# A change to a kernel

A Trainium2 kernel in Tile. Each change is traced through the code before it is run; then its result is given, and at the end why.

## The inputs

From the reference program:

~~~python
D_MODEL = 2048
BATCH = 1
SEQ = 512
DEPTH = 1
D_MIX = D_MODEL
NSA_HEADS = 16
NSA_KV_GROUPS = 4
NSA_REP = NSA_HEADS // NSA_KV_GROUPS
HEAD_DIM = 64
NSA_WIDTH = NSA_HEADS * HEAD_DIM
GMLP_WIDTH = D_MIX - NSA_WIDTH
GMLP_GROUPS = 8
GMLP_GROUP_DIM = GMLP_WIDTH // GMLP_GROUPS
GMLP_CHUNK = 128
CMP_BLOCK = 32
CMP_STRIDE = 16
CMP_HIDDEN = 256
SEL_BLOCK = 64
SEL_TOPK = 16
WINDOW = 512
Q_BLOCK = 128
N_BRANCH = 3
Q_COLS = NSA_WIDTH
KV_COLS = NSA_KV_GROUPS * HEAD_DIM
GATE_COLS = NSA_HEADS * N_BRANCH
IN_COLS = Q_COLS + 6 * KV_COLS + GATE_COLS + 2 * GMLP_WIDTH
D_FF = 5632
CONV_WIDTH = 3
NORM_EPS = 1e-6
LN_EPS = 1e-5
NEG_BIG = -1e30
SEL_BIG = 1e9
kernel_name = "hybrid_nsa_gmlp_convffn"
_drawn_inputs = setup_inputs
def setup_inputs(seed: int = 0) -> dict:
    key = jax.random.key(seed)
    ks = jax.random.split(key, 18)
    f32 = jnp.float32
    nrm = lambda k, shape, s: jax.random.normal(k, shape, f32) * s
    return {
        "x": nrm(ks[0], (BATCH, SEQ, D_MODEL), 1.0),
        "attn_norm_w": 1.0 + nrm(ks[1], (D_MODEL,), 0.02),
        "w_in": nrm(ks[2], (D_MODEL, IN_COLS), D_MODEL ** -0.5),
        "q_norm_w": 1.0 + nrm(ks[3], (HEAD_DIM,), 0.02),
        "k_norm_w": 1.0 + nrm(ks[4], (N_BRANCH, HEAD_DIM), 0.02),
        "cmp_pos": nrm(ks[5], (2, CMP_BLOCK, HEAD_DIM), 0.1),
        "cmp_w1": nrm(ks[6], (2, CMP_BLOCK * HEAD_DIM, CMP_HIDDEN), (CMP_BLOCK * HEAD_DIM) ** -0.5),
        "cmp_w2": nrm(ks[7], (2, CMP_HIDDEN, HEAD_DIM), CMP_HIDDEN ** -0.5),
        "gmlp_ln_w": 1.0 + nrm(ks[8], (GMLP_WIDTH,), 0.02),
        "gmlp_ln_b": nrm(ks[9], (GMLP_WIDTH,), 0.02),
        "spatial_w": nrm(ks[10], (GMLP_GROUPS, GMLP_CHUNK, GMLP_CHUNK), 0.5 * GMLP_CHUNK ** -0.5),
        "spatial_b": 1.0 + nrm(ks[11], (GMLP_GROUPS, GMLP_CHUNK), 0.1),
        "w_out": nrm(ks[12], (D_MIX, D_MODEL), D_MIX ** -0.5),
        "ffn_norm_w": 1.0 + nrm(ks[13], (D_MODEL,), 0.02),
        "w_up": nrm(ks[14], (D_MODEL, 2 * D_FF), D_MODEL ** -0.5),
        "conv_w": nrm(ks[15], (CONV_WIDTH, 2 * D_FF), CONV_WIDTH ** -0.5),
        "conv_b": nrm(ks[16], (2 * D_FF,), 0.02),
        "w_down": nrm(ks[17], (D_FF, D_MODEL), D_FF ** -0.5),
    }
def setup_inputs(seed=0):
    import zlib
    import numpy as np
    out = dict(_drawn_inputs(seed))
    spreads = {}
    factors = {'attn_norm_w': 4.316,
     'q_norm_w': 8.0,
     'k_norm_w': 8.0,
     'gmlp_ln_w': 8.0,
     'gmlp_ln_b': 8.0,
     'ffn_norm_w': 4.065,
     'conv_b': 4.262}
    for name, (base, spread) in spreads.items():
        noise = np.random.default_rng([zlib.crc32(name.encode()), seed]).standard_normal(out[name].shape)
        drawn = base * np.exp(spread * noise) if base else spread * noise
        out[name] = jnp.asarray(drawn.astype(out[name].dtype))
    for name, factor in factors.items():
        out[name] = (out[name] * factor).astype(out[name].dtype)
    return out
~~~

## The kernel

This version passes the check below. Parts that the changes do not touch are left out, as marked.

~~~python
from contextlib import ExitStack
import numpy as np
import concourse.bass as bass
import concourse.tile as tile
from concourse import mybir
from concourse.masks import make_identity
from concourse._compat import with_exitstack
F32 = mybir.dt.float32
F32R = mybir.dt.float32r
I32 = mybir.dt.int32
AF = mybir.ActivationFunctionType
ALU = mybir.AluOpType
PSUM = bass.MemoryType.PSUM
DRAM = bass.MemoryType.DRAM
P = 128
T = 512
D = 2048
KT = D // P
NH, NG, R, DH = 16, 4, 4, 64
NCMP, CS, CB = 31, 16, 32
FF = 5632
FT = FF // P
NEG = -1e34
FLOOR = -1e31
SLOPES = np.power(2.0, -8.0 * np.arange(1, NH + 1) / NH).astype(np.float32)
S1, S2, S3 = 368, 320, 384
FILL = (1, 4, 2, 1)
CHUNKS = (12, 12, 10, 10)
@with_exitstack
def layer(ctx: ExitStack, tc: tile.TileContext, xT, xtok, anw, fnw, w_kc, w_zv, w_zu, w_s1, w_s2, w_s3,
          w_q, cw1, cw2, cpos, qnw, knw, lnw, lnb, spw, spb, woa, wob, wu, wd, cv, dtab, ctab, out):
    nc = tc.nc
    V, A, G, TE = nc.vector, nc.scalar, nc.gpsimd, nc.tensor
    def pool(name, bufs=1, side=None, **kw):
        return tc.tile_pool(name=name, bufs=bufs, side=side, reuse_waits="tile", **kw)
    const = ctx.enter_context(pool("const"))
    ctx_b = ExitStack()
    ctx_g = ExitStack()
    acst = ctx_b.enter_context(pool("acst", side="right"))
    ident = const.tile([P, P], F32, name="ident")
    make_identity(nc, ident)
    ones = const.tile([P, 1], F32, name="ones")
    V.memset(ones, 1.0)
    anw_s = acst.tile([P, KT], F32, name="anw_s")
    nc.sync.dma_start(anw_s, anw)
    warm = const.tile([P, 1], F32, name="warm")
    A.activation(warm, ones, AF.Gelu_apprx_tanh)
    fnw_s = const.tile([P, KT], F32, name="fnw_s")
    G.dma_start(fnw_s, fnw)
    cv_s = const.tile([P, 2 * FT, 4], F32, name="cv_s")
    G.dma_start(cv_s, cv)
    qnw_s = acst.tile([P, NH, DH], F32, name="qnw_s")
# ... lines 53 to 55 left out
    dist = acst.tile([P, T], F32, name="dist")
    G.dma_start(dist, dtab)
    cdist = acst.tile([P, 4, 32], F32, name="cdist")
    G.dma_start(cdist, ctab)
    knw_s = acst.tile([P, 3, DH], F32, name="knw_s")
    for i in range(3):
        G.dma_start(knw_s[:, i], knw[i:i + 1].to_broadcast([P, DH]))
    cpos_s = acst.tile([P, 2, 16], F32, name="cpos_s")
    G.dma_start(cpos_s, cpos)
    gates = acst.tile([P, 4, 48], F32, name="gates")
    rstd = const.tile([P, 4], F32, name="rstd")
    rrow = const.tile([P, T], F32, name="rrow")
    small = ctx.enter_context(pool("small", 2))
    def rsqrt(dst, x):
        n = x.free_size() if hasattr(x, "free_size") else x.shape[-1]
        t = small.tile([P, 32], F32, tag="nt", name="nt")[:, :n]
        ti = small.tile([P, 32], I32, tag="nti", name="nti")[:, :n]
        y = small.tile([P, 32], F32, tag="ny", name="ny")[:, :n]
        V.tensor_scalar(ti, x.bitcast(I32), 1, None, op0=ALU.logical_shift_right)
        V.tensor_scalar(y.bitcast(I32), ti, -1.0, float(0x5F3759DF), op0=ALU.mult, op1=ALU.add)
        for i in range(3):
            V.tensor_tensor(t, x, y, op=ALU.mult)
            V.tensor_tensor(t, t, y, op=ALU.mult)
            V.tensor_scalar(t, t, -0.5, 1.5, op0=ALU.mult, op1=ALU.add)
            V.tensor_tensor(y if i < 2 else dst, y, t, op=ALU.mult)
    def mean_rsqrt(dst, ss, n, eps):
        m = small.tile([P, 32], F32, tag="nm", name="nm")[:, :ss.shape[-1]]
        V.tensor_scalar(m, ss, 1.0 / n, eps, op0=ALU.mult, op1=ALU.add)
        rsqrt(dst, m)
    wraw = ctx.enter_context(pool("wraw", 3))
    wsp = ctx.enter_context(pool("wsp", 3))
    chunks = []
    for j in range(8):
# ... lines 89 to 121 left out
    def load_next(parts=1):
        if len(raws) < len(chunks):
            ap, n = chunks[len(raws)]
            t = wraw.tile([P, 1024], F32, tag="wraw", name="wraw")[:, :n]
            for i in range(parts):
                s = slice(n * i // parts, n * (i + 1) // parts)
                nc.sync.dma_start(t[:, s], ap[:, s])
            raws.append((t, n))
    def split_part(t, n, hi, lo, j, parts, eng):
        s = slice(n * j // parts, n * (j + 1) // parts)
        A.copy(hi[:, s], t[:, s])
        eng.tensor_tensor(lo[:, s], t[:, s], hi[:, s].bitcast(F32), op=ALU.subtract)
    def split_next(parts=0):
        i = len(splits)
        if i < len(chunks):
# ... lines 137 to 139 left out
            hi = wsp.tile([P, 1024], F32R, tag="whi", name="whi")[:, :n]
            lo = wsp.tile([P, 1024], F32R, tag="wlo", name="wlo")[:, :n]
            if not parts:
                parts = 2 if i == 0 else 1
                for j in range(parts):
                    split_part(t, n, hi, lo, j, parts, V)
            splits.append((hi, lo))
            return t, n, hi, lo
    def next_w():
        i = st["i"]
        st["i"] += 1
        while len(splits) < min(i + 2, len(chunks)):
            split_next()
        return splits[i]
    pend = []
    def later(n, fn, *a):
        pend.append([n, fn, a])
    def tick():
        for e in list(pend):
            e[0] -= 1
            if e[0] <= 0:
                pend.remove(e)
                e[1](*e[2])
    def mm3(o, ah, al, bh, bl, start, stop):
        TE.matmul(o, ah, bh, start=start, stop=False)
        TE.matmul(o, ah, bl, start=False, stop=False)
        TE.matmul(o, al, bh, start=False, stop=stop)
    def panel_fm(banks, hs, nk, hook=None):
        for j in range(nk // 2):
            hi, lo = next_w()
            for c in range(4):
                for k in range(2):
                    kt = 2 * j + k
                    w = slice(k * 512 + c * 128, k * 512 + c * 128 + 128)
                    mm3(banks[c], hi[:, w], lo[:, w], hs[kt][0], hs[kt][1], kt == 0, kt == nk - 1)
            if hook:
                hook(j)
            tick()
    def panel_tm(banks, hs, n, hook=None):
        for j in range(8):
            hi, lo = next_w()
            for t in range(4):
                s = slice(t * 128, t * 128 + 128)
                for k in range(2):
                    kt = 2 * j + k
                    w = slice(k * n, k * n + n)
                    o = banks[t][:, :n]
                    TE.matmul(o, hs[kt][0][:, s], hi[:, w], start=kt == 0, stop=False)
                    TE.matmul(o, hs[kt][0][:, s], lo[:, w], start=False, stop=False)
                    TE.matmul(o, hs[kt][1][:, s], hi[:, w], start=False, stop=kt == 15)
            if hook:
                hook(j)
            tick()
    def split(dh, dl, x, eng=None):
        A.copy(dh, x)
        (eng or V).tensor_tensor(dl, x, dh.bitcast(F32), op=ALU.subtract)
    KC = [acst.tile([P, P], F32R, name=f"kc{i}") for i in range(2)]
    VC = acst.tile([32, NG, P], F32R, name="vc")
    dram = ctx.enter_context(pool("dram", space=DRAM))
    QD = [dram.tile([P, R * T], F32R, name=f"qd{g}") for g in range(NG)]
    KD = [dram.tile([P, NG, 4, 2, P], F32R, name=f"kd{i}") for i in range(2)]
    VD = [dram.tile([P, 1024], F32R, name=f"vd{g}") for g in range(NG)]
    AD = [dram.tile([P, 4, 4, P], F32R, name=f"ad{g}") for g in range(NG)]
    with pool("h") as hp, \
            pool("pan", space=PSUM) as pan, \
            pool("mis", 4, space=PSUM) as mis:
        def newpanel():
            return [pan.tile([P, T], F32, tag=f"pb{i}", name=f"pb{i}") for i in range(4)]
        def row_bcast():
            b = pan.tile([P, T], F32, tag="pb0", name="rowb")
            for t in range(4):
                TE.transpose(b[:, t * 128:(t + 1) * 128], rstd[:, t:t + 1].to_broadcast([P, P]), ident)
            A.copy(rrow, b)
        H = []
        for k in range(KT):
            H.append((hp.tile([P, T], F32R, name=f"hh{k}"), hp.tile([P, T], F32R, name=f"hl{k}")))
        gm = ExitStack()
        gm1 = gm.enter_context(pool("gm1"))
        v_s = gm1.tile([P, 4, 1024], F32, name="v_s")
        vsum = gm1.tile([P, 2, 4], F32, name="vsum")
        with pool("cmp") as cp, pool("xin", 3) as xin:
            banks = [mis.tile([P, T], F32, tag="misc", name=f"kv{i}") for i in range(4)]
            ssq = cp.tile([P, 4, 2], F32, name="ssq")
            def load_x(j):
                x2 = xin.tile([P, 2, T], F32, tag="x2", name="x2")
                for k in range(2):
                    nc.sync.dma_start(x2[:, k], xT[j, :, k * T:(k + 1) * T])
                    if j == 0 and k == 0:
                        load_next(2)
                if j == 0:
                    load_next()
                for k in range(2):
                    kt = 2 * j + k
                    A.activation(H[kt][0], x2[:, k], AF.Copy, scale=anw_s[:, kt:kt + 1])
                    V.scalar_tensor_tensor(H[kt][1], x2[:, k], anw_s[:, kt:kt + 1], H[kt][0].bitcast(F32),
                                           op0=ALU.mult, op1=ALU.subtract)
            def sumsq(i):
                t, hf = divmod(i, 2)
                xt = xin.tile([P, 1024], F32, tag="x2", name="xt")
                G.dma_start(xt, xtok[t * 128:(t + 1) * 128, hf * 1024:(hf + 1) * 1024])
                A.activation(xt, xt, AF.Square, accum_out=ssq[:, t, hf:hf + 1])
            load_x(0)
            load_x(1)
            def hook(j):
                if j + 2 < 8:
                    load_x(j + 2)
                if j == 0:
                    sumsq(7)
                if j < 7:
                    sumsq(j)
                if j == 7:
                    s4 = small.tile([P, 4], F32, name="s4")
                    V.tensor_tensor(s4, ssq[:, :, 0], ssq[:, :, 1], op=ALU.add)
                    mean_rsqrt(rstd, s4, D, 1e-6)
                    later(1, row_bcast)
            panel_fm(banks, H, KT, hook)
            BLK = [None, None]
            z = cp.tile([P, 16 * NG], F32, name="z")
            V.memset(z, 0.0)
            def blocks(v, banks):
                bh = cp.tile([P, 16, NG, 32], F32R, tag="bh", name="bh", bufs=2)
                bl = cp.tile([P, 16, NG, 32], F32R, tag="bl", name="bl", bufs=2)
                for b in (bh, bl):
                    V.tensor_copy(b[:, :, :, 31], z.rearrange("p (a b) -> p a b", a=16))
                for f in range(2):
                    raw = cp.tile([P, T], F32, tag="raw", name="raw", bufs=2)
                    V.tensor_tensor(raw, banks[2 * v + f], rrow, op=ALU.mult)
                    for gp in range(2):
                        g = 2 * f + gp
                        rg = cp.tile([P, T], F32, tag="rg", name="rg", bufs=2)
# ... lines 270 to 273 left out
                        bt = cp.tile([P, 2, 8, 31], F32, tag="bt", name="bt")
                        for i in range(2):
                            V.tensor_tensor(bt[:, i], rv[:, :, i:i + NCMP, 0],
                                            cpos_s[:, v, 8 * i:8 * i + 8].rearrange("p (l o) -> p l o", o=1)
                                            .to_broadcast([P, 8, NCMP]), op=ALU.add)
                        bt = bt.rearrange("p i l n -> p (i l) n")
                        A.copy(bh[:, :, g, :31], bt)
                        V.tensor_tensor(bl[:, :, g, :31], bt, bh[:, :, g, :31].bitcast(F32), op=ALU.subtract)
                BLK[v] = bh, bl
            for v in range(2):
                later(1 + v, blocks, v, banks)
            def compress(v):
                bh, bl = BLK[v]
                o = mis.tile([P, T], F32, tag="misc", name="co")[:, :256]
                for j in range(4):
                    hi, lo = next_w()
                    for k in range(4):
                        l2 = 4 * j + k
                        w = slice(k * 256, k * 256 + 256)
                        ah = bh[:, l2].rearrange("p g n -> p (g n)")
                        al = bl[:, l2].rearrange("p g n -> p (g n)")
                        TE.matmul(o, ah, hi[:, w], start=l2 == 0, stop=False)
                        TE.matmul(o, ah, lo[:, w], start=False, stop=False)
                        TE.matmul(o, al, hi[:, w], start=False, stop=l2 == 15)
                ge = cp.tile([P, 256], F32, tag="ge", name="ge", bufs=2)
                A.activation(ge, o, AF.Gelu_apprx_tanh)
                w2 = cp.tile([P, 2, DH], F32, tag="w2", name="w2")
                G.dma_start(w2, cw2[v].rearrange("p (k d) -> p k d", k=2))
                w2h = cp.tile([P, 2, DH], F32R, tag="w2h", name="w2h", bufs=2)
                w2l = cp.tile([P, 2, DH], F32R, tag="w2l", name="w2l", bufs=2)
                split(w2h, w2l, w2)
                later(1, compress2, v, ge, w2h, w2l)
            def compress2(v, ge, w2h, w2l):
                tb = mis.tile([P, T], F32, tag="misc", name="ct")
                for k in range(2):
                    TE.transpose(tb[:, k * 128:(k + 1) * 128], ge[:, k * 128:(k + 1) * 128], ident)
                gh = cp.tile([P, 256], F32R, tag="gh", name="gh")
                gl = cp.tile([P, 256], F32R, tag="gl", name="gl")
                split(gh, gl, tb[:, :256])
                later(1, compress3, v, gh, gl, w2h, w2l)
            def compress3(v, gh, gl, w2h, w2l):
                o2 = mis.tile([P, T], F32, tag="misc", name="co2")[:, :DH]
                for k in range(2):
                    s = slice(k * 128, k * 128 + 128)
                    TE.matmul(o2, gh[:, s], w2h[:, k], start=k == 0, stop=False)
                    TE.matmul(o2, gh[:, s], w2l[:, k], start=False, stop=False)
                    TE.matmul(o2, gl[:, s], w2h[:, k], start=False, stop=k == 1)
                if v == 0:
                    cs = small.tile([P, 1], F32, name="cs")
                    sq = cp.tile([P, DH], F32, tag="sq", name="sq")
                    A.activation(sq, o2, AF.Square, accum_out=cs)
                    cr = small.tile([P, 1], F32, name="cr")
                    mean_rsqrt(cr, cs, DH, 1e-6)
                    kd = cp.tile([P, 2, DH], F32, tag="kd", name="kd")
                    for i in range(2):
                        V.scalar_tensor_tensor(kd[:, i], o2, cr, knw_s[:, 0], op0=ALU.mult, op1=ALU.mult)
                    later(1, compress4, kd)
                else:
                    vt = cp.tile([P, P], F32R, tag="vt", name="vt")
                    split(vt[:, :DH], vt[:, DH:], o2)
                    for g in range(NG):
                        A.copy(VC[:, g], vt[g * 32:(g + 1) * 32].bitcast(F32))
            def compress4(kd):
                tk = mis.tile([P, T], F32, tag="misc", name="ctk")[:, :P]
                TE.transpose(tk, kd.rearrange("p a d -> p (a d)"), ident)
                split(KC[0], KC[1], tk)
            for p in range(2):
                banks = newpanel()
                panel_tm(banks, H, 512, lambda j: compress(p) if j == (5, 1)[p] else None)
                for t in range(4):
                    A.activation(v_s[:, t, p * 512:(p + 1) * 512], banks[t], AF.Gelu_apprx_tanh,
                                 scale=rstd[:, t:t + 1], accum_out=vsum[:, p, t:t + 1])
        bp = ctx_g.enter_context(pool("b", side="right"))
        BB = [[bp.tile([P, T], F32R, name=f"bb{f}_{i}") for i in range(2)] for f in range(8)]
        with pool("ln") as gp:
            lnw_s = gp.tile([P, 1024], F32, name="lnw_s")
            G.dma_start(lnw_s, lnw.to_broadcast([P, 1024]))
            lnb_s = gp.tile([P, 1024], F32, name="lnb_s")
            G.dma_start(lnb_s, lnb.to_broadcast([P, 1024]))
            mu = gp.tile([P, 4], F32, name="mu")
            nmu = gp.tile([P, 4], F32, name="nmu")
            vss = gp.tile([P, 4], F32, name="vss")
            vr = gp.tile([P, 4], F32, name="vr")
            V.tensor_tensor(mu, vsum[:, 0], vsum[:, 1], op=ALU.add)
            V.tensor_scalar(nmu, mu, -1.0 / 1024, None, op0=ALU.mult)
            V.tensor_scalar(mu, mu, 1.0 / 1024, None, op0=ALU.mult)
            for t in range(4):
                jk = gp.tile([P, 1024], F32, tag="jk", name="jk")
                A.activation(jk, v_s[:, t], AF.Square, bias=nmu[:, t:t + 1], accum_out=vss[:, t:t + 1])
            mean_rsqrt(vr, vss, 1024, 1e-5)
            for t in range(4):
                V.tensor_scalar(v_s[:, t], v_s[:, t], mu[:, t:t + 1], vr[:, t:t + 1], op0=ALU.subtract,
                                op1=ALU.mult)
                V.tensor_tensor(v_s[:, t], v_s[:, t], lnw_s, op=ALU.mult)
                V.tensor_tensor(v_s[:, t], v_s[:, t], lnb_s, op=ALU.add)
        with pool("gm2") as gp:
            spb_s = gp.tile([P, 8, P], F32, name="spb_s")
            G.dma_start(spb_s.rearrange("p g t -> p (g t)"), spb.to_broadcast([P, 1024]))
            wth = gp.tile([P, 8, P], F32R, name="wth")
            wtl = gp.tile([P, 8, P], F32R, name="wtl")
            for i in range(2):
                gs = slice(4 * i, 4 * i + 4)
                wt = gp.tile([P, 4, P], F32, tag="wt", name="wt")
# ... lines 377 to 380 left out
            vmix = gp.tile([P, 8, T], F32, name="vmix")
            def mix(g):
                vh = gp.tile([P, 4, P], F32R, tag="vh", name="vh", bufs=2)
                vl = gp.tile([P, 4, P], F32R, tag="vl", name="vl", bufs=2)
                split(vh, vl, v_s[:, :, g * 128:(g + 1) * 128])
                o = mis.tile([P, T], F32, tag="misc", name="mo")
                for n in range(4):
                    mm3(o[:, n * 128:(n + 1) * 128], vh[:, n], vl[:, n], wth[:, g], wtl[:, g], True, True)
                V.tensor_tensor(vmix[:, g].rearrange("p (n t) -> p n t", n=4), o.rearrange("p (n t) -> p n t", n=4),
                                spb_s[:, g:g + 1].to_broadcast([P, 4, P]), op=ALU.add)
            for p in range(2):
                banks = newpanel()
                def hook(j):
                    if p == 0 and j >= 4:
                        mix(2 * (j - 4))
                        mix(2 * (j - 4) + 1)
                panel_fm(banks, H, KT, hook)
                for c in range(4):
                    f = 4 * p + c
                    u = gp.tile([P, T], F32, tag="u", name="u", bufs=2)
# ... lines 401 to 405 left out
        def heads_norm(y, n, w):
            x, sq = y[:, :, 1], y[:, :, 0]
            ss = small.tile([P, 32], F32, tag="hss", name="hss")[:, :n]
            V.tensor_tensor(sq, x, x, op=ALU.mult)
            V.tensor_reduce(ss, sq, axis=mybir.AxisListType.X, op=ALU.add)
            r = small.tile([P, 32], F32, tag="hr", name="hr")[:, :n]
            mean_rsqrt(r, ss, DH, 1e-6)
            V.tensor_tensor(x, x, r.rearrange("p (n o) -> p n o", o=1).to_broadcast([P, n, DH]), op=ALU.mult)
            V.tensor_tensor(x, x, w, op=ALU.mult)
        def evac(tk, banks, n):
            ys = []
            for t in range(4):
                y = tk.tile([P, n, 2, DH], F32, tag="y", name="y", bufs=4)
                A.activation(y[:, :, 1], banks[t][:, :n * DH].rearrange("p (h d) -> p h d", d=DH), AF.Copy,
                             scale=rstd[:, t:t + 1])
                ys.append(y)
            return ys
        with pool("tokq") as tk:
            QT = [tk.tile([P, 4, T], F32R, name=f"qt{g}") for g in range(NG)]
            def queries(q, t, p):
                heads_norm(q, 8, qnw_s[:, p * 8:p * 8 + 8])
                A.copy(q[:, :, 0].bitcast(F32R), q[:, :, 1])
                V.tensor_tensor(q[:, :, 1], q[:, :, 1], q[:, :, 0], op=ALU.subtract)
            def queries_t(q, t, p):
                for gl in range(2):
                    o = mis.tile([P, T], F32, tag="misc", name="qo")
                    for r in range(R):
                        TE.transpose(o[:, r * 128:(r + 1) * 128], q[:, gl * 4 + r].rearrange("p a d -> p (a d)"),
                                     ident)
                    dst = QT[2 * p + gl][:, :, t * 128:(t + 1) * 128]
                    ov = o.rearrange("p (r c) -> p r c", r=R)
                    if gl:
                        A.copy(dst, ov)
                    else:
                        V.tensor_copy(dst, ov)
            def qsave(g):
                nc.sync.dma_start(QD[g].bitcast(F32), QT[g].rearrange("p r t -> p (r t)").bitcast(F32))
            for p in range(2):
                banks = newpanel()
                panel_tm(banks, H, 512)
                for t, y in enumerate(evac(tk, banks, 8)):
                    later(t + 1, queries, y, t, p)
                    later(t + 3, queries_t, y, t, p)
                for i in range(2):
                    later(7 + i, qsave, 2 * p + i)
            banks = newpanel()
            panel_tm(banks, H, S1)
        grp0 = ctx_g.enter_context(pool("grp0", side="right"))
        def group_tiles(pl):
            return (pl.tile([P, R, T], F32R, tag="qt", name="qt"),
                    [pl.tile([P, 4, 2, P], F32R, tag=f"k{i}", name=f"k{i}") for i in range(2)],
                    pl.tile([P, 4, 2, P], F32R, tag="vt", name="vt"))
        def load_q(g, t):
            G.dma_start(t[0].rearrange("p r t -> p (r t)"), QD[g])
        def load_k(g, t):
            for i in range(2):
                G.dma_start(t[1][i], KD[i][:, g])
        def load_v(g, t):
            G.dma_start(t[2].rearrange("p k b c -> p (k b c)"), VD[g])
        first = group_tiles(grp0)
        with pool("tok") as tk:
            VT = tk.tile([P, NG, 4, 2, P], F32R, name="vt")
            def vsplit(t, src, g0, n, br):
                dst = VT[:, g0:g0 + n, t, br]
                s = src.rearrange("p (g d) -> p g d", d=DH)
                A.activation(dst[:, :, :DH], s, AF.Copy, scale=rstd[:, t:t + 1])
                V.scalar_tensor_tensor(dst[:, :, DH:], s, rstd[:, t:t + 1], dst[:, :, :DH].bitcast(F32),
                                       op0=ALU.mult, op1=ALU.subtract)
            def keys(kd, t, br):
                heads_norm(kd, NG, knw_s[:, 1 + br:2 + br].to_broadcast([P, NG, DH]))
                A.copy(kd[:, :, 0], kd[:, :, 1])
            def keys_t(kd, t, br):
                o = mis.tile([P, T], F32, tag="misc", name="ko")
                for g in range(NG):
                    TE.transpose(o[:, g * 128:(g + 1) * 128], kd[:, g].rearrange("p a d -> p (a d)"), ident)
                kh, kl = [tk.tile([P, NG, P], F32R, tag=f"ks{i}", name=f"ks{i}", bufs=2) for i in range(2)]
                split(kh, kl, o.rearrange("p (g c) -> p g c", g=NG))
                G.dma_start(KD[0][:, :, t, br], kh)
                G.dma_start(KD[1][:, :, t, br], kl)
            for t, y in enumerate(evac(tk, banks, NG)):
                later(t + 1, keys, y, t, 0)
                later(t + 3, keys_t, y, t, 0)
            for t in range(4):
                A.activation(gates[:, t], banks[t][:, 256:304], AF.Copy, scale=rstd[:, t:t + 1])
                vsplit(t, banks[t][:, 304:368], 0, 1, 0)
            A.activation(gates, gates, AF.Tanh, scale=0.5)
            V.tensor_scalar(gates, gates, 0.5, 0.5, op0=ALU.mult, op1=ALU.add)
            banks = newpanel()
            panel_tm(banks, H, S2)
            for t, y in enumerate(evac(tk, banks, NG)):
                later(t + 1, keys, y, t, 1)
                later(t + 3, keys_t, y, t, 1)
            later(7, load_q, 0, first)
            later(7, load_k, 0, first)
            for t in range(4):
                vsplit(t, banks[t][:, 256:320], 1, 1, 0)
            banks = newpanel()
            panel_tm(banks, H, S3)
            for t in range(4):
                vsplit(t, banks[t][:, 0:128], 2, 2, 0)
                vsplit(t, banks[t][:, 128:384], 0, 4, 1)
            for g in range(NG):
                G.dma_start(VD[g], VT[:, g].rearrange("p k b c -> p (k b c)"))
                if g == 0:
                    load_v(0, first)
    res_p = ctx.enter_context(pool("res"))
    X1 = [res_p.tile([P, T], F32, name=f"x1_{f}") for f in range(KT)]
    with pool("att") as ap, pool("ps_s", 3, space=PSUM) as pss, pool("ps_t", 3, space=PSUM) as pst, \
            pool("ps_o", 1, space=PSUM) as pso, pool("ps_f", 1, space=PSUM) as psf:
        def load_group(g):
            t = group_tiles(ap if g % 2 else grp0)
            load_q(g, t)
            load_k(g, t)
            load_v(g, t)
            return t
        class Unit:
            def __init__(self, g, qb, grp):
                self.g, self.qb, self.grp = g, qb, grp
                self.nk = (qb + 1) * 128
                self.qs = slice(qb * 128, qb * 128 + 128)
            def start(self):
                qt = self.grp[0]
                self.mx = ap.tile([P, R, 4], F32, tag="mx", name="mx", bufs=2)
                self.sm = ap.tile([P, 3, R], F32, tag="sm", name="sm", bufs=2)
                self.mc = ap.tile([P, R], F32, tag="mc", name="mc", bufs=2)
                self.ps = ps = pss.tile([P, T], F32, tag="s", name="pc")[:, :128]
                for r in range(R):
                    for i in range(2):
                        TE.matmul(ps[:, r * 32:(r + 1) * 32], qt[:, r, self.qs], KC[i][:, g * 32:(g + 1) * 32],
                                  start=i == 0, stop=i == 1)
            def soft_c(self):
                g, qb, ps = self.g, self.qb, self.ps
                self.pc = pc = ap.tile([P, R, 32], F32, tag="pcs", name="pcs", bufs=2)
                for r in range(R):
                    V.tensor_tensor_reduce(out=pc[:, r], in0=ps[:, r * 32:(r + 1) * 32], in1=cdist[:, qb],
                                           scale=-float(SLOPES[g * 4 + r]), scalar=-FLOOR, op0=ALU.add, op1=ALU.min,
                                           accum_out=self.mc[:, r:r + 1])
                V.tensor_tensor(pc, self.mc.rearrange("p (r o) -> p r o", o=1).to_broadcast([P, R, 32]), pc,
                                op=ALU.subtract)
                A.activation(pc, pc, AF.Exp)
                V.tensor_reduce(self.sm[:, 0], pc, axis=mybir.AxisListType.X, op=ALU.add)
                self.pb = [ap.tile([P, R, T], F32, tag="pb", name="pb", bufs=4)[:, :, :self.nk] for _ in range(2)]
            def scores(self, r):
                qt, kt, vt = self.grp
                qb = self.qb
                self.s = []
                for b in range((qb + 2) // 2):
                    k0, k1 = 2 * b, min(2 * b + 2, qb + 1)
                    n = k1 - k0
                    s = pss.tile([P, T], F32, tag="s", name="s")[:, :n * 256]
                    for i in range(2):
                        TE.matmul(s, qt[:, r, self.qs], kt[i][:, k0:k1].rearrange("p k b c -> p (k b c)"),
                                  start=i == 0, stop=i == 1)
                    self.s.append(s.rearrange("p (k r c) -> p k r c", r=2, c=128))
            def soft(self, r):
                qb, pb = self.qb, self.pb
                nb = len(self.s)
                mx = self.mx[:, r]
                for b, sv in enumerate(self.s):
                    k0, k1 = 2 * b, min(2 * b + 2, qb + 1)
                    n = k1 - k0
                    c0 = T - self.nk + k0 * 128
                    for br in range(2):
                        V.tensor_tensor_reduce(
                            out=pb[br][:, r, k0 * 128:k1 * 128].rearrange("p (k c) -> p k c", c=128),
                            in0=sv[:, :, br], in1=dist[:, c0:c0 + n * 128].rearrange("p (k c) -> p k c", c=128),
                            scale=-float(SLOPES[self.g * 4 + r]), scalar=mx[:, 2 + br:3 + br] if b else 3e38,
                            op0=ALU.add, op1=ALU.min,
                            accum_out=mx[:, br:br + 1] if b == nb - 1 else mx[:, 2 + br:3 + br])
            def exp(self, r):
                pb, mx = self.pb, self.mx[:, r]
                for br in range(2):
                    A.activation(pb[br][:, r], pb[br][:, r], AF.Exp, bias=mx[:, br:br + 1], scale=-1.0,
                                 accum_out=self.sm[:, 1 + br, r:r + 1])
            def norm(self):
                g, qb, sm, pc = self.g, self.qb, self.sm, self.pc
# ... lines 582 to 587 left out
                for k in range(qb + 1):
                    for br in range(2):
                        t = self.pb[br][:, :, k * 128:(k + 1) * 128]
                        G.tensor_tensor(t, t, sm[:, 1 + br].rearrange("p (r o) -> p r o", o=1).to_broadcast([P, R, P]),
                                        op=ALU.mult)
                self.todo = [(32, [pc[:, r] for r in range(R)], VC[:, g])]
                for k in range(qb + 1):
                    for br in range(2):
                        self.todo.append((P, [self.pb[br][:, r, k * 128:(k + 1) * 128] for r in range(R)],
                                          self.grp[2][:, k, br]))
            def part(self, i):
                c = {3: (0, 1, 2, 3, 3), 5: (0, 1, 3, 4, 5), 7: (0, 1, 3, 5, 7), 9: (0, 1, 4, 7, 9)}[len(self.todo)]
                return range(c[i], c[i + 1])
            def flip(self, i):
                rows, srcs, vw = self.todo[i]
                pt = pst.tile([P, T], F32, tag="pt", name="pt")
                for r in range(R):
                    TE.transpose(pt[:rows, r * 128:(r + 1) * 128], srcs[r], ident)
                ph = ap.tile([P, T], F32R, tag="ph", name="ph", bufs=3)
                pl = ap.tile([P, T], F32R, tag="pl", name="pl", bufs=3)
                split(ph[:rows], pl[:rows], pt[:rows])
                self.todo[i] = rows, ph, pl, vw
            def values(self, i):
                rows, ph, pl, vw = self.todo[i]
                if i == 0:
                    self.o = pso.tile([P, T], F32, tag="o", name="o")
                TE.matmul(self.o, vw, ph[:rows], start=i == 0, stop=False)
                TE.matmul(self.o, vw, pl[:rows], start=False, stop=i == len(self.todo) - 1)
            def fold1(self):
                self.fo = ap.tile([P, T], F32, tag="fo", name="fo")
                A.copy(self.fo[64:128], self.o[64:128])
            def fold2(self):
                self.af = af = ap.tile([P, 2, P], F32, tag="af", name="af")
                ov = self.o.rearrange("p (f r c) -> p f r c", f=2, r=2)
                fv = self.fo.rearrange("p (f r c) -> p f r c", f=2, r=2)
                for r in range(2):
                    V.tensor_tensor(af[r * 64:(r + 1) * 64], ov[0:64, :, r], fv[64:128, :, r], op=ALU.add)
            def fold3(self):
                at = ap.tile([P, 4, P], F32R, tag="at", name="at", bufs=1)
                split(at[:, 0:2], at[:, 2:4], self.af)
                nc.sync.dma_start(AD[self.g][:, :, self.qb].bitcast(F32), at.bitcast(F32))
        def filler():
            for f in range(KT):
                nc.sync.dma_start(X1[f], xT[f // 2, :, (f % 2) * T:(f % 2 + 1) * T])
                bank = psf.tile([P, T], F32, tag="f", name="f")
                hi, lo = splits[st["i"]]
                st["i"] += 1
                nxt = split_next(2)
                for k in range(8):
                    if k in (1, 4):
                        split_part(*nxt, k // 4, 2, V if f == KT - 1 else G)
                    w = slice(k * 128, k * 128 + 128)
                    mm3(bank, hi[:, w], lo[:, w], BB[k][0], BB[k][1], k == 0, k == 7)
                    yield (X1[f], bank) if k == 7 else None
        fill = filler()
        def add(x):
            if x:
                V.tensor_tensor(x[0], x[1], x[0], op=ALU.add)
        def slot(u, r, n):
            cur = unit(u)
            old, part = (unit(u - 2), 3) if r == 0 else (unit(u - 1), r - 1)
            items = list(old.part(part)) if old else []
            for i in items[:2] if r != 1 else ():
                old.flip(i)
            done = unit(u - 2)
            if r == 1 and done:
                done.fold1()
            if cur:
                if r == 0:
                    cur.start()
                cur.scores(r)
            last = (cur, r - 1) if r else (unit(u - 1), 3)
            if last[0]:
                last[0].exp(last[1])
            x = None
            for _ in range(n):
                add(x)
                x = next(fill, None)
            if cur:
                if r == 0:
                    cur.soft_c()
                cur.soft(r)
            add(x)
            if r == 0 and unit(u - 1):
                unit(u - 1).norm()
# ... lines 673 to 676 left out
            if r == 1 and old:
                old.flip(0)
                return
            for i in items[2:]:
                old.flip(i)
# ... lines 682 to 685 left out
        def unit(u):
            return U[u] if 0 <= u < len(U) else None
        units = [(g, qb) for g in range(NG) for qb in range(4)]
        grps = [first] + [None] * 3
        U = []
        while len(splits) < st["i"] + 1:
            split_next()
        with tc.manual_schedule(engines={mybir.EngineType.SP, mybir.EngineType.PE, mybir.EngineType.DVE, mybir.EngineType.Activation}):
            for _ in range(8):
                add(next(fill))
            for u in range(len(units) + 2):
                if u < len(units):
                    g, qb = units[u]
                    U.append(Unit(g, qb, grps[g]))
                for r in range(R if u <= len(units) else 3):
                    slot(u, r, FILL[r] if u < 12 else FILL[r] // 2 + (r == 0))
                    if u < len(units) and qb == 1 and r == 2 and g + 1 < NG:
                        grps[g + 1] = load_group(g + 1)
            for x in fill:
                add(x)
    ctx_g.close()
    sacc = ctx.enter_context(pool("sacc")).tile([P, T], F32, name="sacc")
    with pool("ps1", 2, space=PSUM) as pan:
        def newpanel():
            return [pan.tile([P, T], F32, tag=f"pb{i}", name=f"pb{i}") for i in range(4)]
        xw = ctx.enter_context(pool("xw"))
        XW = [[xw.tile([P, T], F32R, name=f"x{i}{k}") for i in "hl"] for k in range(KT)]
        def ffn_in(k):
            xh, xl = XW[k]
            A.activation(xh, X1[k], AF.Copy, scale=fnw_s[:, k:k + 1])
            V.scalar_tensor_tensor(xl, X1[k], fnw_s[:, k:k + 1], xh.bitcast(F32), op0=ALU.mult, op1=ALU.subtract)
        with ctx_b, pool("a", side="right") as apool, pool("sq", 2) as sp:
            CAT = []
            for g in range(NG):
                t = apool.tile([P, 4, T], F32R, name=f"a{g}")
# ... lines 721 to 723 left out
            for p in range(4):
                banks = newpanel()
                panel_fm(banks, CAT, 8)
                for c in range(4):
# ... lines 728 to 731 left out
                    else:
                        sq = sp.tile([P, T], F32, tag="sq", name="sq")
# ... lines 734 to 736 left out
        with pool("g", 12) as gpool, pool("cv") as cvp:
            def rstd2(j):
                if j == 4:
                    b = pan.tile([P, T], F32, tag="pb0", name="sb")
                    for t in range(4):
                        TE.matmul(b[:, t:t + 1], sacc[:, t * 128:(t + 1) * 128], ones, start=True, stop=True)
                    mean_rsqrt(rstd, b[:, :4], D, 1e-6)
                if j == 6:
                    b = pan.tile([P, T], F32, tag="pb0", name="sb2")
                    for t in range(4):
                        TE.transpose(b[:, t * 128:(t + 1) * 128], rstd[:, t:t + 1].to_broadcast([P, P]), ident)
                    A.copy(rrow, b)
            HN = [cvp.tile([P, 2 + T], F32, name=f"hn{i}") for i in range(4)]
# ... lines 750 to 752 left out
            for ci, c in enumerate(CHUNKS):
                GT = []
                for p in range(f0 // 2, (f0 + c) // 2):
                    banks = newpanel()
                    panel_fm(banks, XW, KT, rstd2 if p == 0 else None)
                    for i in range(2):
                        f = 2 * p + i
                        y = []
                        for half in range(2):
# ... lines 762 to 764 left out
                            a = cvp.tile([P, T], F32, tag="ya", name="ya", bufs=3)
# ... lines 766 to 771 left out
                        gh = gpool.tile([P, T], F32R, tag="gh", name="gh")
                        gl = gpool.tile([P, T], F32R, tag="gl", name="gl")
# ... lines 774 to 784 left out
def _distance_tables():
    d = np.arange(128)[:, None] + 384 - np.arange(T)[None, :]
    t = np.arange(T).reshape(4, 128, 1).transpose(1, 0, 2)
    n = np.arange(32)
    c = t - (n * CS + 15.5)
    ok = (n * CS + CB - 1 <= t) & (n < NCMP)
    return np.where(d >= 0, -d, NEG).astype(np.float32), np.where(ok, -c, NEG).astype(np.float32)
def _layout(i):
    def panels(w, n):
        k, m = w.shape
        return w.reshape(k // 256, 2, P, m // n, n).transpose(3, 0, 2, 1, 4).reshape(m // n, k // 256, P, 2 * n)
# ... lines 796 to 828 left out
_INS = ["xT", "xtok", "anw", "fnw", "w_kc", "w_zv", "w_zu", "w_s1", "w_s2", "w_s3", "w_q", "cw1", "cw2", "cpos",
        "qnw", "knw", "lnw", "lnb", "spw", "spb", "woa", "wob", "wu", "wd", "cv", "dtab", "ctab"]
def build(nc, shapes):
    args = [nc.dram_tensor(f"in_{n}_dram", shapes[n], F32, kind="ExternalInput").ap() for n in _INS]
    args.append(nc.dram_tensor("out_0_dram", (KT, P, T), F32, kind="ExternalOutput").ap())
    with tile.TileContext(nc) as tc:
        layer(tc, *args)
def kernel(**inputs):
    import concourse.bacc as _bacc
    from concourse.bass_utils import run_bass_kernel_spmd as _run
    nc = _bacc.Bacc("TRN2", target_bir_lowering=False, num_devices=1)
    z = {k: np.ascontiguousarray(v) for k, v in _layout(inputs).items()}
    build(nc, {k: v.shape for k, v in z.items()})
    r = _run(nc, [{f"in_{n}_dram": z[n] for n in _INS}], core_ids=[0])
    o = r.results[0]["out_0_dram"]
    return np.ascontiguousarray(o.reshape(D, T).T).reshape(1, T, D)
~~~

## The check

Each version is built for the chip and then run in the instruction-level simulator with its race detector on. The run must end, and the outputs must be finite and agree with the reference within bounds. A version can fail by a data race, a semaphore race, a deadlock, NaN or inf, wrong values, a read of memory that it has not written, or a refusal by the build. The simulator fills memory that was never written with NaN and refuses most reads of bytes that still belong to an earlier tile. Tile gives a tile its slot at its first write; tiles of one tag take their slots in the order in which the code first writes them, while other ready work may be reordered; a deadlock over slots is found when the kernel is built. The race detector takes semaphore waits and drains, with what follows from them, as order. Queue order serves between TensorE's matmuls and transposes, except in the row-tile case below; on another engine it does not order a compute instruction's write after an earlier compute instruction's read, whatever the distance. It also counts as data races, when nothing orders them, two engines on one PSUM bank and 32-partition quadrant, reads included; two matmuls from different row tiles of one tiling mode into one bank and quadrant; and two Pool instructions in which different Q7 cores both read or both write the same 16 partitions, the cores being counted from each operand's start partition. A wait on an engine's compute instruction covers its earlier compute instructions. Most reads of SBUF or PSUM bytes last written under another tensor's name are refused, padding included.

## Change 1, to the kernel above

~~~diff
--- before.py
+++ after.py
@@ -42,7 +42,7 @@
     ones = const.tile([P, 1], F32, name="ones")
     V.memset(ones, 1.0)
     anw_s = acst.tile([P, KT], F32, name="anw_s")
-    nc.sync.dma_start(anw_s, anw)
+    G.dma_start(anw_s, anw)
     warm = const.tile([P, 1], F32, name="warm")
     A.activation(warm, ones, AF.Gelu_apprx_tanh)
     fnw_s = const.tile([P, KT], F32, name="fnw_s")
@@ -196,7 +196,7 @@
     KC = [acst.tile([P, P], F32R, name=f"kc{i}") for i in range(2)]
     VC = acst.tile([32, NG, P], F32R, name="vc")
     dram = ctx.enter_context(pool("dram", space=DRAM))
-    QD = [dram.tile([P, R * T], F32R, name=f"qd{g}") for g in range(NG)]
+    QD = [dram.tile([P, R, T], F32R, name=f"qd{g}") for g in range(NG)]
     KD = [dram.tile([P, NG, 4, 2, P], F32R, name=f"kd{i}") for i in range(2)]
     VD = [dram.tile([P, 1024], F32R, name=f"vd{g}") for g in range(NG)]
     AD = [dram.tile([P, 4, 4, P], F32R, name=f"ad{g}") for g in range(NG)]
@@ -235,7 +235,7 @@
                                            op0=ALU.mult, op1=ALU.subtract)
             def sumsq(i):
                 t, hf = divmod(i, 2)
-                xt = xin.tile([P, 1024], F32, tag="x2", name="xt")
+                xt = xin.tile([P, 1024], F32, tag="xt", name="xt", bufs=2)
                 G.dma_start(xt, xtok[t * 128:(t + 1) * 128, hf * 1024:(hf + 1) * 1024])
                 A.activation(xt, xt, AF.Square, accum_out=ssq[:, t, hf:hf + 1])
             load_x(0)
@@ -243,15 +243,7 @@
             def hook(j):
                 if j + 2 < 8:
                     load_x(j + 2)
-                if j == 0:
-                    sumsq(7)
-                if j < 7:
-                    sumsq(j)
-                if j == 7:
-                    s4 = small.tile([P, 4], F32, name="s4")
-                    V.tensor_tensor(s4, ssq[:, :, 0], ssq[:, :, 1], op=ALU.add)
-                    mean_rsqrt(rstd, s4, D, 1e-6)
-                    later(1, row_bcast)
+                sumsq(j)
             panel_fm(banks, H, KT, hook)
             BLK = [None, None]
             z = cp.tile([P, 16 * NG], F32, name="z")
@@ -280,6 +272,12 @@
                         A.copy(bh[:, :, g, :31], bt)
                         V.tensor_tensor(bl[:, :, g, :31], bt, bh[:, :, g, :31].bitcast(F32), op=ALU.subtract)
                 BLK[v] = bh, bl
+            def stat():
+                s4 = small.tile([P, 4], F32, name="s4")
+                V.tensor_tensor(s4, ssq[:, :, 0], ssq[:, :, 1], op=ALU.add)
+                mean_rsqrt(rstd, s4, D, 1e-6)
+            stat()
+            later(1, row_bcast)
             for v in range(2):
                 later(1 + v, blocks, v, banks)
             def compress(v):
@@ -420,8 +418,20 @@
                              scale=rstd[:, t:t + 1])
                 ys.append(y)
             return ys
+        grp0 = ctx_g.enter_context(pool("grp0", side="right"))
+        def group_tiles(pl):
+            return (pl.tile([P, R, T], F32R, tag="qt", name="qt"),
+                    [pl.tile([P, 4, 2, P], F32R, tag=f"k{i}", name=f"k{i}") for i in range(2)],
+                    pl.tile([P, 4, 2, P], F32R, tag="vt", name="vt"))
+        def load_q(g, t):
+            G.dma_start(t[0], QD[g])
+        def load_k(g, t):
+            for i in range(2):
+                G.dma_start(t[1][i], KD[i][:, g])
+        def load_v(g, t):
+            G.dma_start(t[2].rearrange("p k b c -> p (k b c)"), VD[g])
+        first = group_tiles(grp0)
         with pool("tokq") as tk:
-            QT = [tk.tile([P, 4, T], F32R, name=f"qt{g}") for g in range(NG)]
             def queries(q, t, p):
                 heads_norm(q, 8, qnw_s[:, p * 8:p * 8 + 8])
                 A.copy(q[:, :, 0].bitcast(F32R), q[:, :, 1])
@@ -432,42 +442,34 @@
                     for r in range(R):
                         TE.transpose(o[:, r * 128:(r + 1) * 128], q[:, gl * 4 + r].rearrange("p a d -> p (a d)"),
                                      ident)
-                    dst = QT[2 * p + gl][:, :, t * 128:(t + 1) * 128]
+                    g = 2 * p + gl
+                    dst = first[0][:, :, t * 128:(t + 1) * 128] if g == 0 else tk.tile([P, R, P], F32R, tag="qs",
+                                                                                     name="qs", bufs=4)
                     ov = o.rearrange("p (r c) -> p r c", r=R)
                     if gl:
                         A.copy(dst, ov)
                     else:
                         V.tensor_copy(dst, ov)
-            def qsave(g):
-                nc.sync.dma_start(QD[g].bitcast(F32), QT[g].rearrange("p r t -> p (r t)").bitcast(F32))
+                    if g:
+                        nc.sync.dma_start(QD[g][:, :, t * 128:(t + 1) * 128].bitcast(F32), dst.bitcast(F32))
             for p in range(2):
                 banks = newpanel()
                 panel_tm(banks, H, 512)
                 for t, y in enumerate(evac(tk, banks, 8)):
                     later(t + 1, queries, y, t, p)
                     later(t + 3, queries_t, y, t, p)
-                for i in range(2):
-                    later(7 + i, qsave, 2 * p + i)
             banks = newpanel()
             panel_tm(banks, H, S1)
-        grp0 = ctx_g.enter_context(pool("grp0", side="right"))
-        def group_tiles(pl):
-            return (pl.tile([P, R, T], F32R, tag="qt", name="qt"),
-                    [pl.tile([P, 4, 2, P], F32R, tag=f"k{i}", name=f"k{i}") for i in range(2)],
-                    pl.tile([P, 4, 2, P], F32R, tag="vt", name="vt"))
-        def load_q(g, t):
-            G.dma_start(t[0].rearrange("p r t -> p (r t)"), QD[g])
-        def load_k(g, t):
-            for i in range(2):
-                G.dma_start(t[1][i], KD[i][:, g])
-        def load_v(g, t):
-            G.dma_start(t[2].rearrange("p k b c -> p (k b c)"), VD[g])
-        first = group_tiles(grp0)
         with pool("tok") as tk:
-            VT = tk.tile([P, NG, 4, 2, P], F32R, name="vt")
+            VT = tk.tile([P, NG - 1, 4, 2, P], F32R, name="vt")
             def vsplit(t, src, g0, n, br):
-                dst = VT[:, g0:g0 + n, t, br]
                 s = src.rearrange("p (g d) -> p g d", d=DH)
+                if g0 == 0:
+                    vsplit1(t, first[2][:, t, br:br + 1], s[:, :1])
+                    g0, n, s = 1, n - 1, s[:, 1:]
+                if n:
+                    vsplit1(t, VT[:, g0 - 1:g0 - 1 + n, t, br], s)
+            def vsplit1(t, dst, s):
                 A.activation(dst[:, :, :DH], s, AF.Copy, scale=rstd[:, t:t + 1])
                 V.scalar_tensor_tensor(dst[:, :, DH:], s, rstd[:, t:t + 1], dst[:, :, :DH].bitcast(F32),
                                        op0=ALU.mult, op1=ALU.subtract)
@@ -480,8 +482,9 @@
                     TE.transpose(o[:, g * 128:(g + 1) * 128], kd[:, g].rearrange("p a d -> p (a d)"), ident)
                 kh, kl = [tk.tile([P, NG, P], F32R, tag=f"ks{i}", name=f"ks{i}", bufs=2) for i in range(2)]
                 split(kh, kl, o.rearrange("p (g c) -> p g c", g=NG))
-                G.dma_start(KD[0][:, :, t, br], kh)
-                G.dma_start(KD[1][:, :, t, br], kl)
+                for i, k in enumerate((kh, kl)):
+                    G.dma_start(KD[i][:, 1:, t, br], k[:, 1:])
+                    G.tensor_copy(first[1][i][:, t, br], k[:, 0].bitcast(F32))
             for t, y in enumerate(evac(tk, banks, NG)):
                 later(t + 1, keys, y, t, 0)
                 later(t + 3, keys_t, y, t, 0)
@@ -495,8 +498,6 @@
             for t, y in enumerate(evac(tk, banks, NG)):
                 later(t + 1, keys, y, t, 1)
                 later(t + 3, keys_t, y, t, 1)
-            later(7, load_q, 0, first)
-            later(7, load_k, 0, first)
             for t in range(4):
                 vsplit(t, banks[t][:, 256:320], 1, 1, 0)
             banks = newpanel()
@@ -504,10 +505,8 @@
             for t in range(4):
                 vsplit(t, banks[t][:, 0:128], 2, 2, 0)
                 vsplit(t, banks[t][:, 128:384], 0, 4, 1)
-            for g in range(NG):
-                G.dma_start(VD[g], VT[:, g].rearrange("p k b c -> p (k b c)"))
-                if g == 0:
-                    load_v(0, first)
+            for g in range(1, NG):
+                G.dma_start(VD[g], VT[:, g - 1].rearrange("p k b c -> p (k b c)"))
     res_p = ctx.enter_context(pool("res"))
     X1 = [res_p.tile([P, T], F32, name=f"x1_{f}") for f in range(KT)]
     with pool("att") as ap, pool("ps_s", 3, space=PSUM) as pss, pool("ps_t", 3, space=PSUM) as pst, \
~~~

### Trace

1. The hunks, in order.
 - `anw_s` load moves from the sync queue to `G.dma_start`.
 - `QD[g]` becomes a 3-D `[P, R, T]` DRAM tile.
 - `sumsq` uses its own tag `xt`, bufs=2, instead of sharing `x2`.
 - The hook loses the j == 0 / j == 7 cases and calls `sumsq(j)`.
 - New `stat()` after `panel_fm`, then `later(1, row_bcast)`, which uses PSUM tag `pb0`.
 - `grp0`, `group_tiles`, the loaders and `first` move above `tokq`.
 - `QT` goes. `queries_t` writes `first[0]` for g == 0, else a `qs` tile (bufs=4) stored straight to `QD[g]`.
 - `VT` shrinks to NG - 1 groups. `vsplit` sends group 0 to `first[2]` through `vsplit1`.
 - `keys_t` stores `KD[i][:, 1:, t, br]` and copies group 0 to `first[1][i]` on Pool.
 - The `later(7, load_q/load_k)` calls and `load_v(0, first)` go. `VD` is saved for g = 1..3.

2. `anw_s`: first read by `A.activation(H[kt][0], ..., scale=anw_s[:, kt:kt + 1])`. The tile is still written in full by a DMA, and Tile puts the semaphore wait on the reader whichever engine issued it. Closed.

3. Space in the `cmp` phase, since `xin` grows by 2 x 4096 = 8192 bytes. Printed tiles, small ones rounded up to 32 bytes:
 - const: 512+32+32+64+1408+32+2048 = 4128.
 - acst: 64+4096+2048+512+768+128+768+1024+2048 = 11456.
 - small: 1728. wraw: 12288. wsp: 24576. H: 65536. gm1: 16416.
 - cmp: 32+256+32768+4096+4096+1984+2048+512+2048+2048+256+512+512 = 51168.
 - xin: 12288+8192 = 20480.
 The sum is 207776 bytes. The Trainium skill's SBUF page gives about 208 KiB usable, leaving about 5,000. The printed tiles fit. Lines 53-55, 89-121 and 270-273 are not shown and are not guessed at.

4. Sums of squares: j = 0..7 calls `sumsq(0)` to `sumsq(7)`; `divmod(i, 2)` covers t 0..3 and both halves, so all eight `ssq` columns are written before `stat()` reads them. In the old code the j == 0 hook did 7 and 0, to the same coverage. Values hold.

5. When does `row_bcast` now run? In the old code `later(1, row_bcast)` was called inside `hook(7)`, and `panel_fm` calls `tick()` right after the hook, so the count went from 1 to 0 and `row_bcast` was traced at once, before any `newpanel()`. In the new code `stat()` and `later(1, row_bcast)` stand after `panel_fm(banks, H, KT, hook)` has returned, so its last tick has passed. The functions defined in between call no `tick()`. The next tick is in `panel_tm(banks, H, 512, ...)` for p = 0, at the end of j = 0.

6. Does `rrow` still precede its readers in trace order? `pend` holds `row_bcast` with 1, `blocks(0)` with 1 and `blocks(1)` with 2. The tick walks `list(pend)` in order, so `row_bcast` is traced before `blocks(0)`. Program order is right, and the suspicion moves to the PSUM slot.

7. `row_bcast` takes `b = pan.tile([P, T], F32, tag="pb0", name="rowb")`. `pan` is `pool("pan", space=PSUM)`, bufs=1, so tag `pb0` has one slot. Who first writes it? `banks = newpanel()` makes a `pb0` tile and `panel_tm` j = 0, t = 0 writes it with `TE.matmul(o, ..., start=kt == 0, ...)`, before the tick. So the panel's `banks[0]` is first in the tag and `rowb` second. `rowb` can have the slot only when `banks[0]` is released: after its matmuls of j = 7 (`stop=kt == 15`) and after the `A.activation(v_s[:, t, ...], banks[t], AF.Gelu_apprx_tanh, ...)` that reads it.

8. Could the scheduler simply run j = 1..7 first, `rowb` later? The matmuls of j = 1..5 do not need `rrow`. The hook at j = 5, `compress(p) if j == (5, 1)[p]`, does: its matmuls read `bh, bl = BLK[v]`, made in `blocks(0)` from `V.tensor_tensor(raw, banks[2 * v + f], rrow, op=ALU.mult)`, and `rrow` is written by `A.copy(rrow, b)` from `rowb`. So `compress(0)` comes after the release of `banks[0]`.

9. Can j = 6 and 7 pass `compress(0)`? Weights go through `next_w()` in sequence. Counting from 0: `panel_fm` takes 0..7, panel p = 0 takes 8..13 for j = 0..5, `compress(0)` takes 14..17, then j = 6 takes 18 and j = 7 takes 19. `whi` and `wlo` sit in `wsp`, bufs = 3, and tiles of one tag are first written in code order. Chunk 17 needs a slot of 14..16, and chunk 18 needs the release of the slots of 15 or earlier. Chunks 14, 15 and 16 are read by the matmuls of `compress(0)` and cannot be released before those run. So chunk 18 cannot be written and j = 6 cannot start.

10. The ring: `rowb` waits for slot `pb0`; `banks[0]` waits for j = 6, 7; j = 6 waits for a `whi` slot; that waits for `compress(0)`; that waits for `bh`; `bh` waits for `rrow`; `rrow` waits for `rowb`. Every link is printed; the elided lines inside `blocks` do not remove the `raw` multiply by `rrow`. Reordering other ready work cannot open it, as each link is a slot or a data dependence.

11. Group 0's new route: `first[0]` gets its four t slices from p = 0, gl = 0. `first[1][i][:, t, br]` gets eight copies. Pool reads SBUF `k[:, 0]` and writes SBUF, which is legal for it. `first[2]` gets br 0 from the `S1` panel and br 1 from `S3`, both 64-column halves. All bytes are written before `Unit` reads them.

12. The saved groups: `VT` index g - 1 gets group 1 from columns 256:320, groups 2 and 3 from 0:128, and all three for br = 1 from `s[:, 1:]`. `KD[:, 1:]`, `QD[1..3]` and `VD[1..3]` match what `load_group(g)` reads for g = 1..3. `t[0]` and `QD[g]` are both `[P, R, T]`. For n = 1 with g0 = 0, `s[:, 1:]` is an empty view that no instruction uses; how the builder takes it is not shown, and the verdict does not rest on it.

13. `tokq` space: `QT` gave up 32 KiB; `grp0` takes 20 KiB and `qs` 8 KiB, so the phase shrinks. `queries_t` at count t + 3 <= 6 still runs inside the next eight-tick panel, so no `tk` tile is used past its pool.

14. Weighing: the ring of step 10 holds on every schedule and is met when slots are allotted, before any instruction runs, so it ranks above the unknown of step 12. The build is expected to report a slot deadlock around `pb0`, `whi` and `rrow`.

Verdict before the run: it deadlocks (chance of passing: 4 in 100).

### Result

The version deadlocked.

~~~text
DeadlockException: Deadlock detected!
Tile rowb_580 (needed by I-581, InstMatmult from kernel.py::211) is waiting for a slot of tag 'pb0' of pool 'pan' (bufs=1); all of that tag's slots are held by pb0_546.
Tile whi_855 (needed by I-857, InstTensorCopy from kernel.py::132) is waiting for a slot of tag 'whi' (without tag= or offset=, a tile's tag is its name) of pool 'wsp' (bufs=3); all of that tag's slots are held by whi_788, whi_819, whi_837.
Tile wraw_904 (needed by I-905, InstDMACopy from kernel.py::128) is waiting for a slot of tag 'wraw' (without tag= or offset=, a tile's tag is its name) of pool 'wraw' (bufs=3); all of that tag's slots are held by wraw_835, wraw_853, wraw_871.
If the tiles on a line above must be live at the same time, raise bufs= for their tag or give some of them another tag.
  line 840, in kernel: build(nc, {k: v.shape for k, v in z.items()})
  line 833, in build: with tile.TileContext(nc) as tc:
~~~

## Trying a fix

Steps 7 to 10 found this ring. `rowb_580` waits for `pb0_546`, the panel's `banks[0]`. By allocation order `whi_788`, `whi_819` and `whi_837` are chunks 14 to 16, so `whi_855` is chunk 17, one before step 9's 18; `wraw_904` backs up behind the stalled splits.

~~~diff
--- before.py
+++ after.py
@@ -278,5 +278,5 @@
                 mean_rsqrt(rstd, s4, D, 1e-6)
             stat()
-            later(1, row_bcast)
+            row_bcast()
             for v in range(2):
                 later(1 + v, blocks, v, banks)
~~~

Called at once, `row_bcast` traces `rowb` before `newpanel()`, so its first write takes `pb0` ahead of `banks[0]`, and its release needs only `A.copy(rrow, b)`. That copy needs `rstd`, complete after `stat()`. Both `blocks` calls still follow. No tile or byte is added. The deadlock came on leaving `TileContext`, so tracing passed the empty view. The rerouted group 0 and the early `grp0` remain untested, a modest risk. Chance of passing: 87 in 100.

The patched version passed the check.

The run confirms that the deadlock is gone and nothing else fails the check; the patched version was not run on a chip. The patch cures the fault for the check and keeps `stat()` outside the hook. The first panel's matmuls into `banks[0]` now come after `A.copy(rrow, b)`, as in the kernel above. Calling `stat()` and `row_bcast()` at the end of `hook(7)`, with `stat` defined before `panel_fm` is called, would be another place to mend; that was not run.

## Why change 1 failed

The deciding rule is Tile's: a slot goes by first write, in code order within a tag, and with one slot the next tile waits for the last use of the one before. In the kernel above `later` was called inside `hook(7)`, and the `tick()` right after that hook ran `row_bcast` before any `newpanel()`. The direct call restores that order.

On a chip. The build stops while the instructions are being ordered, so no program exists and nothing reaches a chip.

The trace in hindsight. The forecast was right. Step 5 decided it by finding that `panel_fm`'s last tick had passed, and steps 7 to 10 closed the ring. The words "Every link is printed" in step 10 go too far: the way from `raw` to `bt` inside `blocks` runs through lines 270 to 273, which are left out. Recounted, 207776 bytes in step 3 and weights 14 to 17 in step 9 hold. Step 3 rests on printed tiles only, and step 9 does not mention the hidden lines of `split_next`; the message agrees with the ring all the same. Step 9 ends on chunk 18, while the split already stops at chunk 17, which the same step says needs a slot of 14 to 16. The doubt of step 12 about the empty `s[:, 1:]` is settled for the check: the patched version keeps that line and passes.

To carry over. When deferred work is moved past the loop whose tick used to run it, find the tick that now runs it and check whether tiles written before it in the code hold every slot of a tag that the deferred work needs, until work that itself depends on the deferred result.
